# A change to a kernel

A Trainium2 kernel in raw Bass. Each change is traced through the code before it is run; then its result is given, and at the end why.

## The inputs

From the reference program:

~~~python
D_MODEL = 1024
BATCH = 1
SEQ = 256
DEPTH = 2
MEM_LEN = 256
HEAD_DIM = 64
ROPE_THETA = 500000.0
ROPE_DIM = HEAD_DIM // 4
NORM_EPS = 1e-5
POOL_WINDOWS = (2, 4, 8, 16)
POOL_GROUPS = 4
POOL_GROUP_DIM = D_MODEL // 16
POOL_DIM = POOL_GROUPS * POOL_GROUP_DIM
MOBA_HEADS = (D_MODEL - POOL_DIM) // HEAD_DIM
MOBA_DIM = MOBA_HEADS * HEAD_DIM
MOBA_BLOCK = 256
MOBA_TOPK = 3
MOBA_QC = 16
AB_IN = POOL_DIM + 3 * MOBA_DIM
NSA_HEADS = D_MODEL // HEAD_DIM
NSA_GROUPS = 4
NSA_HPG = NSA_HEADS // NSA_GROUPS
NSA_KV_DIM = NSA_GROUPS * HEAD_DIM
CMP_LEN = 32
CMP_STRIDE = 16
CMP_HIDDEN = 4 * HEAD_DIM
SLC_BLOCK = 64
SLC_TOPN = 16
WINDOW = 512
NSA_QC = 32
FORCE_SCORE = 1e4
C_IN = NSA_HEADS * HEAD_DIM + 6 * NSA_KV_DIM + 3 * NSA_HEADS
XA_HEADS = 4
XA_DIM = XA_HEADS * HEAD_DIM
D_FF = 2816
N_EXPERTS = 8
TOP_K = 2
D_FF_EXPERT = 3584
N_EVEN = (DEPTH + 1) // 2
N_ODD = DEPTH // 2
kernel_name = 'hybrid_pool_moba_nsa_moe_decoder'
~~~

The reference program's inputs, by name, type and shape:

~~~text
x: float32 [1, 256, 1024]
mem: float32 [1, 256, 1024]
positions: int32 [256]
norm_g: float32 [2, 3, 1024]
mem_g: float32 [1024]
final_g: float32 [1024]
w_in_ab: float32 [1, 1024, 2560]
pool_w: float32 [1, 4, 64, 64]
pool_scale: float32 [1, 256]
w_out_ab: float32 [1, 1024, 1024]
ffn_w_gate: float32 [1, 1024, 2816]
ffn_w_up: float32 [1, 1024, 2816]
ffn_w_down: float32 [1, 2816, 1024]
w_in_c: float32 [1, 1024, 2608]
cmp_pe_k: float32 [1, 32, 64]
cmp_pe_v: float32 [1, 32, 64]
cmp_k_w1: float32 [1, 2048, 256]
cmp_k_w2: float32 [1, 256, 64]
cmp_v_w1: float32 [1, 2048, 256]
cmp_v_w2: float32 [1, 256, 64]
w_out_c: float32 [1, 1024, 1024]
router_w: float32 [1, 1024, 8]
moe_w_gate: float32 [1, 8, 1024, 3584]
moe_w_up: float32 [1, 8, 1024, 3584]
moe_w_down: float32 [1, 8, 3584, 1024]
xa_wq: float32 [2, 1024, 256]
xa_wkv: float32 [2, 1024, 512]
xa_wo: float32 [2, 256, 1024]
~~~

## The kernel

This version passes the check below. Parts that the changes do not touch are left out, as marked.

~~~python
import math
from contextlib import ExitStack, contextmanager
import numpy as np
import concourse.bass as bass
from concourse import mybir
F32 = mybir.dt.float32
F32R = mybir.dt.float32r
BF16 = mybir.dt.bfloat16
I32 = mybir.dt.int32
U32 = mybir.dt.uint32
ALU = mybir.AluOpType
ACT = mybir.ActivationFunctionType
AX = mybir.AxisListType.X
P = 128
D = 1024
S = 256
TT = S // P
KD = D // P
DH = 64
# ... lines 20 to 24 left out
POOL = 256
MOBA = D - POOL
MOBA_UNITS = MOBA // 256
GROUPS = 4
CMP_LEN, CMP_STRIDE = 32, 16
GELU_CUBE, GELU_IN = 0.044715, math.sqrt(2.0 / math.pi)
NCMP = (S - CMP_LEN) // CMP_STRIDE + 1
CMP_HID = 256
KV = 256
C_IN = D + 6 * KV + 48
FF = 2816
FSTEP = 256
# ... lines 37 to 39 left out
ESTEP = 512
# ... lines 41 to 54 left out
DV = DH + 1
QA0, KA0, VA0 = POOL, POOL + MOBA, POOL + 2 * MOBA
KC0, VC0, KS0 = D, D + KV, D + 2 * KV
VS0 = D + 3 * KV
VW0 = VS0 + GROUPS * DV
KW0 = VW0 + GROUPS * DV
# ... lines 61 to 63 left out
class Tally:
    def __init__(self):
        self.n, self.i, self.per = {}, None, {}
    def value(self, sem):
        n = self.n.get(sem.name, 0)
        per = self.per.get(sem.name, 0)
        return n if self.i is None or not per else self.i * per + n
    def next(self, sem, k=1):
        self.n[sem.name] = self.n.get(sem.name, 0) + k
        return self.value(sem)
    @contextmanager
    def loop(self, eng, start, count, per):
        before = dict(self.n)
# ... lines 77 to 86 left out
        got = {s: self.n[s] - before.get(s, 0) for s in self.n if self.n[s] - before.get(s, 0)}
# ... lines 88 to 92 left out
def build(nc, x, mem, positions, norm_g, mem_g, final_g, w_in_ab, pool_w, pool_scale, w_out_ab,
# ... lines 94 to 97 left out
    with ctx:
        def sb(name, shape, dt=F32):
            return ctx.enter_context(nc.sbuf_tensor(name, shape, dt))
        def sem(name):
            return ctx.enter_context(nc.semaphore(name))
        def align(name, into, to=ALIGN, off=0):
            short = (off - (nc.sbuf_base + 31) // 32 * 32) % to
            if short:
                into.enter_context(nc.sbuf_tensor(name, [P, short // 4], F32))
# ... lines 107 to 109 left out
        in_ring.enter_context(nc.sbuf_tensor("to_mem_lo", [P, MEM_LO_SLOT * SLOT + SLOT // 2], F32))
        mem_lo = in_ring.enter_context(nc.sbuf_tensor("mem_lo", [P, KD, S], F32R))
        in_ring.enter_context(nc.sbuf_tensor("to_mem_hi", [P, (MEM_HI_SLOT - MEM_LO_SLOT - 1) * SLOT + SLOT // 2], F32))
# ... lines 113 to 126 left out
        band = sb("band", [P, 4, TT, S])
        before = sb("before", [P, P], BF16)
# ... lines 129 to 155 left out
        rms = sb("rms", [P, TT])
        rstd = sb("rstd", [P, TT])
        first_table = sb("first_table", [P, 1])
# ... lines 159 to 165 stand in the diff
        cmx = sb("cmx", [P, 4, 32])
        top = sb("top", [P, TT, 8])
        topi = sb("topi", [P, TT, 8], U32)
# ... lines 169 to 180 left out
        def early(name, shape, dt=F32):
            return trunk.enter_context(nc.sbuf_tensor(name, shape, dt))
# ... lines 183 to 204 left out
        v_heads = u[:, :, VA0:VA0 + 12 * DV].rearrange("p t (h d) -> p t h d", d=DV)
        align("before_attention", trunk)
        attention = ExitStack()
        att = attention.enter_context(nc.sbuf_tensor("att", [P, 6144], F32))
# ... lines 209 to 214 left out
        moba_qT = att[:, 0:1536].rearrange("p (i j s) -> p i j s", i=MOBA_UNITS, j=2)
        moba_kT = att[:, 3072:4608].rearrange("p (i j s) -> p i j s", i=MOBA_UNITS, j=2)
        nsa_probs = [att[:, 4608:6144], att[:, 3072:4608]]
# ... lines 218 to 233 stand in the diff
        x_pT = late[:, 0:2048].rearrange("p (k c) -> p k c", k=4)
        x_qT = u[:, 0, D:D + 512].rearrange("p (j s) -> p j s", j=2)
        x_kT = [kvm[:, layer, :, 0:256] for layer in range(2)]
# ... lines 237 to 260 left out
        ps = ctx.enter_context(nc.psum_tensor("ps", [P, 8, 512], F32))
# ... lines 262 to 268 left out
        act_turn_full, act_turn_done = sem("act_turn_full"), sem("act_turn_done")
        dve_turn_full, dve_turn_done = sem("dve_turn_full"), sem("dve_turn_done")
        scores_ready, nmax_ready, probs_ready = sem("scores_ready"), sem("nmax_ready"), sem("probs_ready")
        two_nmax_ready = sem("two_nmax_ready")
        pv_full, pv_done = sem("pv_full"), sem("pv_done")
        kv_split, X_ready = sem("kv_split"), sem("X_ready")
        mlp_full, hid_ready = sem("mlp_full"), sem("hid_ready")
# ... lines 276 to 281 stand in the diff
        dve_step, act_step = sem("dve_step"), sem("act_step")
        squared, rms_ready, rstd_ready = sem("squared"), sem("rms_ready"), sem("rstd_ready")
        pooled_full, pooled_ready = sem("pooled_full"), sem("pooled_ready")
        down_full = [sem(f"down_full_{tt}") for tt in range(TT)]
        xT_full, hT_hi_ready, hT_lo_ready = sem("xT_full"), sem("hT_hi_ready"), sem("hT_lo_ready")
# ... lines 287 to 292 left out
        gains_loaded = sem("gains_loaded")
# ... lines 294 to 297 left out
        heads_ready = sem("heads_ready")
# ... lines 299 to 363 left out
        FIRST_SLOTS = {ks: (MOE_FIRST + j) % RING for j, ks in enumerate(FIRST_ORDER)}
        LOOP_SLOTS = {ks: (MOE_FIRST + len(FIRST_ORDER) + j) % RING for j, ks in enumerate(LOOP_ORDER)}
        END_SLOT = (MOE_FIRST + len(FIRST_ORDER)) % RING
        FIRST_PARTS = PARTS * len(FIRST_ORDER)
# ... lines 368 to 374 stand in the diff
        def widths(n):
            flat = KD * n
            return [min(span(n), flat - at) for at in range(0, flat, span(n))]
        def by_head(v, d=DH):
# ... lines 379 to 405 left out
        def prob_of(buf, causal_, tt):
            if causal_ and tt == 0:
                return buf[:, 0:512].rearrange("p (c k) -> p c k", c=4)
            at = 512 if causal_ else tt * 1024
            return buf[:, at:at + 1024].rearrange("p (c k) -> p c k", c=4)
        def slot_of(is_causal, k):
            return k if is_causal else (k + 2) % 4
        def home(other, k):
            if other is None:
                return pT[:, k, :]
            return u[:, k, other[0]:other[0] + 512] if k < 2 else u[:, :, other[1]:other[1] + 256]
        def home_block(other, k, c):
            if other is None or k < 2:
                return home(other, k)[:, c * P:(c + 1) * P]
            return u[:, c // 2, other[1] + c % 2 * P:other[1] + (c % 2 + 1) * P]
        def from_bank(bank, dst, n, rows_=P):
            src = ps[0:rows_, bank, 0:n]
            return src.rearrange("p (t c) -> p t c", t=2) if len(dst.shape) == 3 else src
        def blocks_of(causal_):
            return [(tt, kc) for tt in range(TT) for kc in range(TT) if not causal_ or kc <= tt]
# ... lines 426 to 428 left out
        def y_rows(m):
            k = m // 2 * 4 + m % 2
            return slice(k, k + 3, 2)
# ... lines 432 to 535 left out
        def _(pool):
            steps = [0]
            def step(ins):
                ins.then_inc(pool_step, 1)
                steps[0] += 1
                pool.wait_ge(pool_step, steps[0])
# ... lines 542 to 582 left out
            pool.nop().then_inc(consts_ready, 1)
            pool.wait_ge(pv_done, 2)
            for rounds_ in range(NE - 1, 2 * NE - 1, TT):
# ... lines 586 to 592 stand in the diff
            def fetch(round_):
                pool.dma_start(row_of[:, :], row_table[bass.ds(round_ * P, P), :]).then_inc(row_of_loaded, 16)
# ... lines 595 to 637 left out
        def _(pe):
# ... lines 639 to 769 left out
            def y_turn(blocks, bank=5):
                pe.wait_ge(heads_ready, t.next(heads_ready))
                if bank == 5:
                    bank_free(dve_turn_full, dve_turn_done)
                else:
                    pe.wait_ge(probs_ready, 2 * scores.k)
                for j, blk in enumerate(blocks):
                    mm = pe.transpose(ps[:, bank, j * P:(j + 1) * P], blk, ident[:, :])
                mm.then_inc(xT_full, 1)
                t.next(xT_full)
# ... lines 780 to 791 left out
            def pairs_of(cols):
                return [u[:, tt, c:c + P] for c in cols for tt in range(TT)]
            def scores(q_of, k_of, is_causal, between=None, q_stands=None, tts=range(TT)):
# ... lines 795 to 797 left out
                for tt in tts:
# ... lines 799 to 801 left out
                    if a:
                        pe.wait_ge(probs_ready, 2 * a - 1 + tt)
                    for j in range(2):
                        if tt == 0 and q_stands is not None:
                            q_stands(j)
                        for par in range(2):
                            mm = pe.matmul(ps[:, 2 * tt + par, j * keys:(j + 1) * keys], q_of(par, j)[:, tt * P:(tt + 1) * P],
                                           k_of(par, j)[:, 0:keys], start=(j == 0), stop=not is_causal, skip_group_check=True)
                    if is_causal:
                        for par in range(2):
                            mm = pe.matmul(ps[:, 2 * tt + par, 0:2 * keys].rearrange("p (h k) -> p h k", h=2)[:, :, keys - P:keys],
                                           identb[:, :], causal[:, :].unsqueeze(1).to_broadcast([P, 2, P]),
# ... lines 814 to 824 stand in the diff
                        turn(blocks, act_turn_full, act_turn_done, 0)
                    elif by_dve(is_causal, tt, kc):
# ... lines 827 to 829 left out
                    of_tile = turn_probs.stand.setdefault((a, tt), {})
# ... lines 831 to 835 left out
            def pv_free(tt):
                if pv_free.last[tt]:
                    pe.wait_ge(pv_done, pv_free.last[tt])
            pv_free.last = [0, 0]
            def weighted(a, to, v_of, is_causal, halfway=None, tts=range(TT), bank_of=lambda tt: 6 + tt):
                blocks = blocks_of(is_causal)
                for tt in tts:
                    for done in (act_turn_done, dve_turn_done):
                        if done in turn_probs.stand[a, tt]:
                            pe.wait_ge(done, turn_probs.stand[a, tt][done])
# ... lines 846 to 853 left out
                    mm.then_inc(pv_full, 1)
                    pv_free.last[tt] = t.next(pv_full)
            def keep_going(bank, n):
                for _ in range(n):
                    pe.matmul(ps[:, bank, :], zeros[:, 0:DH].bitcast(BF16), zeros[:, :].bitcast(BF16), start=True, stop=True,
                              skip_group_check=True)
# ... lines 860 to 866 left out
            def second_v(q, ks, low_half):
# ... lines 868 to 876 left out
                for k in ks:
                    for tt in range(TT):
                        to, at = ps[:, V1_BANK, tt * 256:(tt + 1) * 256], slice(tt * P, (tt + 1) * P)
                        w = slice(k % 4 * 256, (k % 4 + 1) * 256)
                        if low_half:
                            mm = pe.matmul(to, mem_hi[:, k, at], f_w_lo[:, second_v.st, w], start=False, stop=(k == KD - 1),
                                           skip_group_check=True)
                            continue
                        one = pe.matmul(to, mem_hi[:, k, at], f_w_hi[:, second_v.st, w], start=(k == tt == 0), stop=False,
                                        skip_group_check=True)
# ... lines 887 to 1085 left out
            for j, (c0, n) in enumerate(IN_C):
                project(n, fresh if j == 0 else None, between=(lambda: turn_half(xs, 1, x_added(4))) if j == 0 else None,
                        after={0: first_plain_q} if j == 5 else {})
# ... lines 1089 to 1119 left out
            def hidden_turn():
                pe.wait_ge(gelu_ready, 1)
                dve_turn([hid_rows[:, kc * P:(kc + 1) * P] for kc in range(2)])
            def compressed():
                pe.wait_ge(hid_ready, 1)
                bank_free(dve_turn_full, dve_turn_done)
                for at in (0, DH):
                    for kc in range(2):
                        pe.matmul(ps[at:at + DH, 5, 0:GROUPS * NCMP], w2[:, 0, kc, :], hidT[:, 0, kc, :],
                                  start=(kc == 0), stop=(kc == 1))
                for p in range(2):
                    for kc in range(2):
                        mm = pe.matmul(ps[0:8 * NCMP, 5, (p + 1) * DH:(p + 2) * DH], hid_v[:, kc, p, :], w2[:, 1, kc, :],
                                       start=(kc == 0), stop=(kc == 1))
                mm.then_inc(dve_turn_full, 1)
                t.next(dve_turn_full)
            def cmp_scores():
                pe.wait_ge(cmp_kv_ready, 1)
                bank_free(dve_turn_full, dve_turn_done)
                for p in range(2):
                    for hd in range(4):
                        mm = pe.matmul(ps[32 * hd:32 * (hd + 1), 5, p * S:(p + 1) * S], kcmpT[:, p, :],
                                       qcT[2 * p + hd // 2][:, hd % 2, :], start=True, stop=True, skip_group_check=True)
                mm.then_inc(dve_turn_full, 1)
                t.next(dve_turn_full)
            def cmp_back():
                pe.wait_ge(cmp_copied, 1)
                dve_turn([cmp_sT[:, p, tt * P:(tt + 1) * P] for tt in range(TT) for p in range(2)])
            def cmp_turn():
                pe.wait_ge(cmp_probs, 1)
# ... lines 1150 to 1161 stand in the diff
                pe.wait_ge(act_turn_done, q_stand[2 * p + hp])
# ... lines 1163 to 1178 stand in the diff
                act_turn(pairs_of((m * 256, m * 256 + P)))
                q_stand[m] = t.value(act_turn_full)
            def nsa_turn_k(p):
                dve_turn(pairs_of((KS0 + p * P, KW0 + p * P)))
                k_stand[p] = t.value(dve_turn_full)
            nsa_turn_q(0)
# ... lines 1185 to 1187 left out
            x_stands()
            nsa_scores(0, 0)
            hidden(range(7, 10))
# ... lines 1191 to 1268 stand in the diff
            b = 6
            def logits(k0):
# ... lines 1271 to 1318 left out
            def part(terms, bnks, first_, last):
# ... lines 1320 to 1384 left out
            def last_down(c, first_terms):
# ... lines 1386 to 1395 left out
                for q in range(PARTS):
                    pe.wait_ge(lo_ready, lo_at + q + 1)
                    mm = pe.matmul(ps[:, c, :], a_hi[:, q, :], w_lo[:, st[q], at], start=False, stop=(q == PARTS - 1),
                                   skip_group_check=True)
# ... lines 1400 to 1417 left out
        def _(sc_):
            t = Tally()
            def step(ins):
                ins.then_inc(act_step, 1)
                sc_.wait_ge(act_step, t.next(act_step))
            def turned_block(dst, n=512, rows_=P, scale=1.0, bank=4):
                sc_.wait_ge(act_turn_full, t.next(act_turn_full))
                sc_.activation(dst, from_bank(bank, dst, n, rows_), ACT.Copy, scale=scale).then_inc(act_turn_done, 1)
# ... lines 1426 to 1438 left out
            def pair_in(gain, k0, b, hi=hT_hi):
                sc_.wait_ge(xT_full, t.next(xT_full))
# ... lines 1441 to 1446 left out
            def squares(c, of=xs, into=ss):
                if c:
                    sc_.wait_ge(squared, t.value(squared))
                for tt in range(TT):
                    half = of[:, tt, c * 512:(c + 1) * 512]
                    sc_.activation(half if of is mem_x else junk[tt], half, ACT.Square, scale=D ** -0.5,
                                   accum_out=into[:, c, tt:tt + 1]).then_inc(squared, 1)
# ... lines 1454 to 1462 left out
            def take(pieces, by):
                c = t.next(acc_full[0])
                sc_.wait_ge(acc_full[0], c)
# ... lines 1466 to 1472 stand in the diff
                    keys = P if is_causal and tt == 0 else S
                    pr = prob_of(buf, is_causal, tt)
                    if tt or two_first is None:
                        sc_.wait_ge(nmax_ready, 2 * a + tt + 1)
                    else:
                        sc_.wait_ge(two_nmax_ready, two_first)
                    for c in range(4):
                        if tt == 0 and c == 2 and two_first is not None:
# ... lines 1481 to 1487 stand in the diff
                    if not is_causal and (tt, kc) == (0, 1):
                        t.next(act_turn_full)
                    elif not by_dve(is_causal, tt, kc):
                        turned_block(to(slot_of(is_causal, k)), bank=0 if last and tt == kc == 1 else 4)
            def y_high(ks, bank=5):
                sc_.wait_ge(xT_full, t.next(xT_full))
                sc_.activation(hT_hi[:, ks, :], ps[:, bank, :].rearrange("p (k s) -> p k s", k=2), ACT.Copy).then_inc(hT_hi_ready, 1)
            def k_stands(layer):
                sc_.wait_ge(act_turn_full, t.next(act_turn_full))
                sc_.activation(x_kT[layer], ps[:, 4, :].rearrange("p (j s) -> p j s", j=2), ACT.Copy, scale=SCALE).then_inc(act_turn_done, 1)
            def cross(layer, slot, wo_slot):
# ... lines 1499 to 1511 left out
                sc_.activation(x_qT[:, 0, :], ps[:, (c - 1) % 2, 0:S], ACT.Copy).then_inc(acc_free[0], 1)
# ... lines 1513 to 1526 left out
                if layer == 0:
                    sc_.wait_ge(v1_full, 1)
                    for tt in range(TT):
                        to = kvm_v[:, 1, tt, :, 0:DH]
                        sc_.activation(to, like(to, ps[:, V1_BANK, tt * 256:(tt + 1) * 256]), ACT.Copy,
                                       scale=m_rstd[:, tt:tt + 1]).then_inc(v1_taken, 1)
# ... lines 1533 to 1636 left out
            def silus(s):
                for tt in range(TT):
                    sc_.activation(sgate[:, tt * FSTEP:(tt + 1) * FSTEP], ps[:, bank_of(s) + tt, 0:FSTEP], ACT.Silu,
                                   scale=rstd[:, tt:tt + 1]).then_inc(silu_ready, 1)
# ... lines 1641 to 1696 left out
            def gates():
                sc_.wait_ge(acc_free[0], 18)
                sc_.wait_ge(acc_free[1], 18)
                sc_.activation(sg[:, :, :], u[:, :, GL0:GL0 + 48], ACT.Tanh, scale=0.5).then_inc(gates_ready, 1)
# ... lines 1701 to 1703 left out
            def mlp_tanh():
                sc_.wait_ge(cube_ready, 1)
                sc_.activation(hid_rows, hid_cube, ACT.Tanh, scale=GELU_IN).then_inc(tanh_ready, 1)
            def cmp_exps():
                sc_.wait_ge(cmp_shifted, 1)
                sc_.activation(ec[:, :, :, :], sc[:, :, :, :], ACT.Exp).then_inc(cmp_exp, 1)
# ... lines 1710 to 1718 stand in the diff
                turned_block(pcT[:, :, :].rearrange("p g s -> p (g s)"), rows_=8 * NCMP)
            def out_high(q):
                if q == 0:
                    t.next(weights_ready[(MID_FIRST + len(IN_C)) % RING], 16)
                    t.next(weights_ready[(MID_FIRST + len(IN_C) + 1) % RING], 16)
                    arrived(MOE_FIRST - 4)
                high(MOE_FIRST - 4, q)
            nsa_q(0)
            take(c_pieces(5, 0), rstd[:, 0:1])
            nsa_exps(0, 0)
            nsa_q(3)
# ... lines 1730 to 1777 stand in the diff
                high(MOE_FIRST - 3, q)
            cross(1, MOE_FIRST - 2, MOE_FIRST - 1)
            for half in range(2):
                sc_.wait_ge(xT_full, t.value(xT_full) + 1)
                t.next(xT_full, 2)
# ... lines 1783 to 1788 left out
            def gap_tanh():
                sc_.activation(first_table[:, :], eps[:, :], ACT.Silu)
                sc_.wait_ge(gap_ready, t.next(gap_ready))
                sc_.activation(gap[:, 1, :], gap[:, 0, :], ACT.Tanh, scale=0.5).then_inc(gap_half_tanh, 1)
# ... lines 1793 to 1803 left out
            def scale_tokens(tt):
                sc_.wait_ge(tokens_gained, tt + 1)
                sc_.activation(h[:, tt, :], h[:, tt, :], ACT.Copy, scale=rstd[:, tt:tt + 1]).then_inc(tokens_ready, 1)
# ... lines 1807 to 1875 left out
        def _(ve):
            t = Tally()
            def step(ins):
                ins.then_inc(dve_step, 1)
                ve.wait_ge(dve_step, t.next(dve_step))
            def turned_block(dst, n=512, scale=None):
                ve.wait_ge(dve_turn_full, t.next(dve_turn_full))
                if scale is None:
                    ins = ve.tensor_copy(dst, from_bank(5, dst, n))
                else:
                    ins = ve.tensor_scalar(dst, from_bank(5, dst, n), scale, None, ALU.mult)
                ins.then_inc(dve_turn_done, 1)
# ... lines 1888 to 1921 left out
            def add_x(tt, c, full, n):
                part = xs[:, tt, c * 512:(c + 1) * 512]
# ... lines 1924 to 1941 left out
            def heads_stand():
                ve.wait_ge(dve_step, t.value(dve_step))
                ve.nop().then_inc(heads_ready, 1)
            def tops(a, is_causal, by=None, between=None, tts=range(TT)):
                for tt in tts:
# ... lines 1947 to 1951 left out
                    if by is not None and tt == 0:
                        for par, stands in enumerate((two_nmax_ready, nmax_ready)):
                            two = mine[:, 2 * par:2 * par + 2]
                            step(ve.tensor_reduce(two, ps[:, par, :].rearrange("p (j k) -> p j k", j=2), AX, ALU.max, negate=True))
                            ve.tensor_scalar(two, two, by[:, 0:1], None, ALU.mult).then_inc(stands, 1)
# ... lines 1957 to 1964 left out
            def turn_probs(to, is_causal, layer=None):
                for k, (tt, kc) in enumerate(blocks_of(is_causal)):
                    if by_dve(is_causal, tt, kc):
                        turned_block(to(slot_of(is_causal, k)))
                    elif not is_causal and tt == 0:
                        ve.wait_ge(act_turn_full, x_turned[layer])
                        ve.tensor_copy(to(slot_of(is_causal, k)), ps[:, 4, :]).then_inc(act_turn_done, 1)
            def y_low(ks, bank=5):
                t.next(xT_full)
# ... lines 1974 to 2002 stand in the diff
                r = [rt[:, j, :, 0:n, :] for j in range(4)]
                ve.tensor_tensor(r[0], lo, c, ALU.mult)
# ... lines 2005 to 2011 left out
            def cross(layer, slot, wo_slot):
# ... lines 2013 to 2019 left out
                if layer == 0:
                    ve.wait_ge(dve_turn_full, t.next(dve_turn_full))
                    ve.tensor_scalar(x_kT[1], from_bank(7, x_kT[1], 512), SCALE, None, ALU.mult).then_inc(dve_turn_done, 1)
# ... lines 2023 to 2025 left out
                ve.tensor_copy(x_qT[:, 1, :], ps[:, b, 0:S]).then_inc(acc_free[1], 1)
# ... lines 2027 to 2032 left out
                def y_lows(tt):
                    ve.wait_ge(hT_hi_ready, t.next(hT_hi_ready))
                    t.next(xT_full)
                    ve.tensor_tensor(hT_lo[:, 6:8, tt * P:(tt + 1) * P], ps[:, 4 + tt, 0:2 * P].rearrange("p (k s) -> p k s", k=2),
                                     hT_hi[:, 6:8, tt * P:(tt + 1) * P].bitcast(F32), ALU.subtract).then_inc(hT_lo_ready, 1)
# ... lines 2038 to 2252 left out
            def turned_hidden():
                ve.wait_ge(dve_turn_full, t.next(dve_turn_full))
                got = ps[:, 5, 0:2 * P].rearrange("p (k v g n) -> p k v g n", k=2, v=2, g=GROUPS)[:, :, :, :, 0:NCMP]
# ... lines 2256 to 2264 left out
            def compressed():
                ve.wait_ge(dve_turn_full, t.next(dve_turn_full))
                for par in range(2):
                    half = slice(par * DH, (par + 1) * DH)
                    ve.tensor_copy(kcmpT[half, :, par * NCMP:(par + 1) * NCMP],
                                   ps[half, 5, 0:GROUPS * NCMP].rearrange("p (m b n) -> p m b n", m=2, b=2)[:, :, par, :])
                for p in range(2):
                    ins = ve.tensor_tensor(vbd[:, p], ps[0:8 * NCMP, 5, (p + 1) * DH:(p + 2) * DH].unsqueeze(1).to_broadcast([8 * NCMP, 8, DH]),
                                           of_head[0:8 * NCMP, :].unsqueeze(2).to_broadcast([8 * NCMP, 8, DH]), ALU.mult)
                step(ins)
                ve.nop().then_inc(dve_turn_done, 1)
                ve.nop().then_inc(cmp_kv_ready, 1)
            def cmp_copy():
                ve.wait_ge(dve_turn_full, t.next(dve_turn_full))
                ve.tensor_copy(cmp_sT[:, :, :].rearrange("p g s -> p (g s)"), ps[:, 5, :]).then_inc(dve_turn_done, 1)
                ve.wait_ge(dve_turn_done, t.value(dve_turn_full))
                ve.nop().then_inc(cmp_copied, 1)
            def cmp_add():
# ... lines 2283 to 2290 left out
                ins.then_inc(dve_turn_done, 1)
                ve.wait_ge(dve_turn_done, t.value(dve_turn_full))
            def cmp_shift():
# ... lines 2294 to 2296 left out
                ve.tensor_tensor(flat, flat, cmx[:, 0, :].unsqueeze(2).to_broadcast([P, 32, NCMP]), ALU.subtract).then_inc(cmp_shifted, 1)
            sgv = sg[:, :, :].rearrange("p t (h b) -> p t h b", b=3)
            def cmp_weigh():
# ... lines 2300 to 2303 left out
                step(ve.reciprocal(cmx[:, 2, :], cmx[:, 1, :]))
                step(ve.tensor_tensor(cmx[:, 3, :].rearrange("p (t h) -> p t h", t=TT),
                                      cmx[:, 2, :].rearrange("p (t h) -> p t h", t=TT), sgv[:, :, :, 0], ALU.mult))
                ve.tensor_tensor(flat, flat, cmx[:, 3, :].unsqueeze(2).to_broadcast([P, 32, NCMP]), ALU.mult).then_inc(cmp_probs, 1)
# ... lines 2308 to 2332 stand in the diff
            nsa_k(1)
# ... lines 2334 to 2401 stand in the diff
            add_both(0, low.ended)
            low(MOE_FIRST - 3, 2)
            low(MOE_FIRST - 3, 3)
            parts = cross(1, MOE_FIRST - 2, MOE_FIRST - 1)
            for half in range(2):
                ve.wait_ge(xT_full, t.next(xT_full, 2))
# ... lines 2408 to 2424 left out
            ve.tensor_tensor(member[:, :, :], hot[:, 0], hot[:, 1], ALU.add).then_inc(members_ready, 1)
# ... lines 2426 to 2551 left out
def kernel(**inputs):
# ... lines 2553 to 2558 left out
    for name in _INS:
        a = _np.ascontiguousarray(inputs[name])
        arrays[f"in_{name}"] = a
        args.append(nc.dram_tensor(f"in_{name}", a.shape, _mybir.dt.from_np(a.dtype), kind="ExternalInput").ap())
# ... lines 2563 to 2566 left out
~~~

## The check

Each version is built for the chip and then run in the instruction-level simulator with its race detector on. The run must end, and the outputs must be finite and agree with the reference within bounds. A version can fail by a data race, a semaphore race, a deadlock, NaN or inf, wrong values, a read of memory that it has not written, or a refusal by the build. The simulator fills memory that was never written with NaN and refuses most reads of bytes that still belong to an earlier tile.

## Change 1, to the kernel above

~~~diff
--- before.py
+++ after.py
@@ -159,7 +159,8 @@
         m_ss, m_rstd = sb("m_ss", [P, 2, TT]), sb("m_rstd", [P, TT])
         nmax = sb("nmax", [P, 2, 8])
         rinv = sb("rinv", [P, 8])
-        coef = sb("coef", [P, 8])
+        coef = sb("coef", [P, 2, 8])
+        sums = sb("sums", [P, 2, 8])
         sg = sb("sg", [P, TT, 48])
         kcmpT = sb("kcmpT", [P, 2, 32])
         hidT = sb("hidT", [P, 2, 2, GROUPS * NCMP])
@@ -218,16 +219,14 @@
         nsa_qT = att[:, 0:2048].rearrange("p (m j s) -> p m j s", m=4, j=2)
         nsa_kT = att[:, 2048:3072].rearrange("p (g b s) -> p g b s", g=2, b=2)
         pT = flat_band[:, 0:1536].rearrange("p (k c) -> p k c", k=3)
-        MOBA_OTHER, NSA_OTHER = (KA0, KA0 + 512), (VC0, KW0)
-        NSA_Y = (5, 1, 3, 5)
-        IN_OTHER, FRESH = (5, 7), (0, 2, 4, 6)
+        MOBA_OTHER = (KA0, KA0 + 512)
+        NSA_UNITS = 8
+        NSA_Y = (6, 7, 6, 7)
         pcT = flat_band[0:8 * NCMP, 1536:2048].rearrange("p (g s) -> p g s", g=2)
         X = flat_band[:, :].rearrange("p (v f g n j) -> p v f g n j", v=2, f=2, g=GROUPS, n=16)
         late = h[:, :, :].rearrange("p t d -> p (t d)")
         vbd = late[0:8 * NCMP, 1024:2048].rearrange("p (g h d) -> p g h d", g=2, h=8)
         rt_c = first_kv[:, 0:1024].rearrange("p (j t h r) -> p j t h r", j=4, t=TT, h=16)
-        branch = [late[:, 512:1024].rearrange("p (t b j d) -> p t b j d", t=TT, b=2, j=2),
-                  u[:, :, KC0:KC0 + KV].rearrange("p t (b j d) -> p t b j d", b=2, j=2)]
         qcT = [hT[:, 0:2, :], late[:, 0:512].rearrange("p (j s) -> p j s", j=2),
                u[:, :, KC0:KC0 + KV], u[:, :, VC0:VC0 + KV]]
         x_probs = hT[:, :, :].rearrange("p a s -> p (a s)")
@@ -276,6 +275,7 @@
         mlp_squared, cube_ready, tanh_ready, gelu_ready = (sem("mlp_squared"), sem("cube_ready"), sem("tanh_ready"),
                                                            sem("gelu_ready"))
         roped = sem("roped")
+        coef_ready, probs_scaled, nsa_weighed = sem("coef_ready"), sem("probs_scaled"), sem("nsa_weighed")
         v1_full, v1_taken = sem("v1_full"), sem("v1_taken")
         cmp_kv_ready = sem("cmp_kv_ready")
         cmp_copied, cmp_shifted, cmp_exp, cmp_probs = sem("cmp_copied"), sem("cmp_shifted"), sem("cmp_exp"), sem("cmp_probs")
@@ -368,7 +368,7 @@
         NPARTS = PARTS * len(LOOP_ORDER)
         SLOT_LOADS = {w: 16 * len(LOOP_ORDER) // RING for w in weights_ready}
         head_loads, mid_loads, trunk_loads = {}, {}, {}
-        x_pv_bank = {}
+        x_pv_bank, nsa_last_turn = {}, []
         x_turned = {}
         def span(n):
             return min(KD, PART // n) * n
@@ -586,7 +586,13 @@
                 pool.dma_start(results[rounds_ * P:(rounds_ + TT) * P, :], x[0]).then_inc(results_filled, 16)
             pool.dma_start(row_table.rearrange("(r s) c -> r (s c)", s=P),
                            zeros[0:2 * NE, 0:P].bitcast(U32)).then_inc(table_cleared, 16)
-            pool.wait_ge(pv_done, 2 * (MOBA_UNITS + 1 + 2 + 8))
+            for a in range(NSA_UNITS):
+                for tt in range(TT):
+                    pr = prob_of(nsa_probs[a % 2], True, tt)
+                    pool.wait_ge(coef_ready, 2 * a + tt + 1)
+                    pool.tensor_tensor(pr, pr, coef[:, a % 2, 4 * tt:4 * tt + 4].unsqueeze(2).to_broadcast(list(pr.shape)),
+                                       ALU.mult).then_inc(probs_scaled, 1)
+            pool.wait_ge(nsa_weighed, 1)
             pool.dma_start(moe_g, norm_g[1, 2].partition_broadcast(P)).then_inc(gains_loaded, 16)
             pool.dma_start(fin_g, final_g.partition_broadcast(P)).then_inc(gains_loaded, 16)
             t = Tally()
@@ -814,11 +820,14 @@
                                            start=False, stop=True, skip_group_check=True)
                     mm.then_inc(scores_ready, 1)
             scores.k = 0
-            def turn_probs(a, buf, is_causal, between=None, only=None, last=False):
+            def turn_probs(a, buf, is_causal, between=None, only=None, last=False, scaled=None):
                 for tt, kc in blocks_of(is_causal)[slice(0, None) if only is None else only]:
                     if between is not None and (tt, kc) == (1, 0):
                         between()
-                    pe.wait_ge(probs_ready, 2 * a + tt + 1)
+                    if scaled is None:
+                        pe.wait_ge(probs_ready, 2 * a + tt + 1)
+                    else:
+                        pe.wait_ge(probs_scaled, 2 * scaled + tt + 1)
                     pr = prob_of(buf, is_causal, tt)
                     blocks = [pr[:, c, kc * P:(kc + 1) * P] for c in range(4)]
                     if last and tt == kc == 1:
@@ -1150,12 +1159,18 @@
                 act_turn([ec[:, tt, 8 * p:8 * (p + 1), :].rearrange("p h n -> p (h n)") for p in range(2) for tt in range(TT)],
                          8 * NCMP)
                 cmp_turn.stand = t.value(act_turn_full)
-            def cmp_weighted(p, tt):
+            def y_stands(m):
+                mm = y_stands.last
+                mm.then_inc(xT_full, 1)
+                y_stands.at[m] = y_turn.stand = t.next(xT_full)
+            y_stands.at = {}
+            def cmp_weighted(m):
                 pe.wait_ge(act_turn_done, cmp_turn.stand)
-                pv_free(tt)
-                pe.matmul(ps[:, 6 + tt, :], pcT[:, p, tt * P:(tt + 1) * P],
-                          vbd[:, p, :, :].rearrange("p h d -> p (h d)"), start=True, stop=True).then_inc(pv_full, 1)
-                pv_free.last[tt] = t.next(pv_full)
+                p, hp = m // 2, m % 2
+                for par in range(2):
+                    y_stands.last = pe.matmul(ps[:, NSA_Y[m], par * S:(par + 1) * S],
+                                              vbd[:, p, 4 * par + 2 * hp:4 * par + 2 * hp + 2, :].rearrange("p h d -> p (h d)"),
+                                              pcT[:, p, :], start=False, stop=False, skip_group_check=True)
             nsa = scores.k
             def nsa_scores(a, tt):
                 p, hp, br = a // 4, a // 2 % 2, a % 2
@@ -1163,16 +1178,24 @@
                 pe.wait_ge(dve_turn_done, k_stand[p])
                 scores(lambda par, j: nsa_qT[half_of(par), 2 * p + hp, j, :], lambda par, j: nsa_kT[half_of(par), p, br, :], True, tts=[tt])
             def nsa_weighted(a, tt):
-                p, br = a // 4, a % 2
-                if a == 0 and tt == 1:
-                    pe.wait_ge(gelu_ready, 1)
-                weighted(nsa + a, lambda k, c: home_block(NSA_OTHER if a in IN_OTHER else None, k, c),
-                         lambda par, j, kc: v_heads[:, kc, 4 * br + 2 * p + par, :], True, tts=[tt])
+                p, m, br = a // 4, a // 2, a % 2
+                for done in (act_turn_done, dve_turn_done):
+                    if done in turn_probs.stand[nsa + a, tt]:
+                        pe.wait_ge(done, turn_probs.stand[nsa + a, tt][done])
+                if tt == br == 0 and m >= 2:
+                    pe.wait_ge(hT_lo_ready, y_stands.at[m - 2])
+                for k, (at, kc) in enumerate(blocks_of(True)):
+                    if at != tt:
+                        continue
+                    for par in range(2):
+                        for j in range(2):
+                            half = slice(j * DH, (j + 1) * DH)
+                            y_stands.last = pe.matmul(ps[half, NSA_Y[m], par * S + tt * P:par * S + (tt + 1) * P],
+                                                      v_heads[:, kc, 4 * br + 2 * p + par, 0:DH],
+                                                      home_block(None, k, 2 * par + j), start=(tt == br == par == 0), stop=False,
+                                                      skip_group_check=True)
             def nsa_probs_turn(a, k):
-                turn_probs(nsa + a, nsa_probs[a % 2], True, only=slice(k, k + 1), last=a == 7)
-            def nsa_y(m):
-                at = m // 2 * 512 + m % 2 * P
-                y_turn(pairs_of((at, at + 256)), bank=NSA_Y[m])
+                turn_probs(nsa + a, nsa_probs[a % 2], True, only=slice(k, k + 1), scaled=a)
             pe.wait_ge(roped, 2)
             q_stand, k_stand = {}, {}
             def nsa_turn_q(m):
@@ -1191,78 +1214,80 @@
             nsa_scores(0, 1)
             nsa_turn_q(3)
             hidden(range(10, 16))
+            nsa_scores(1, 0)
             nsa_probs_turn(0, 0)
-            nsa_scores(1, 0)
+            nsa_turn_q(1)
+            nsa_scores(1, 1)
+            hidden_turn()
+            nsa_scores(2, 0)
             nsa_probs_turn(0, 1)
             nsa_probs_turn(0, 2)
-            nsa_scores(1, 1)
-            nsa_turn_q(1)
+            nsa_scores(2, 1)
             nsa_weighted(0, 0)
-            hidden_turn()
+            compressed()
+            nsa_probs_turn(1, 0)
             nsa_weighted(0, 1)
-            nsa_scores(2, 0)
-            nsa_probs_turn(1, 0)
-            compressed()
-            nsa_scores(2, 1)
+            nsa_turn_q(2)
+            nsa_scores(3, 0)
+            nsa_probs_turn(1, 1)
+            nsa_probs_turn(1, 2)
+            nsa_scores(3, 1)
+            cmp_scores()
             nsa_weighted(1, 0)
-            nsa_probs_turn(1, 2)
-            nsa_probs_turn(1, 1)
-            nsa_scores(3, 0)
-            nsa_turn_q(2)
-            cmp_scores()
+            nsa_probs_turn(2, 0)
             nsa_weighted(1, 1)
-            nsa_probs_turn(2, 2)
-            nsa_probs_turn(2, 1)
-            nsa_scores(3, 1)
-            nsa_probs_turn(2, 0)
             cmp_back()
             nsa_scores(4, 0)
-            nsa_weighted(2, 1)
+            nsa_probs_turn(2, 1)
+            nsa_probs_turn(2, 2)
             nsa_scores(4, 1)
-            nsa_probs_turn(3, 2)
-            nsa_probs_turn(3, 1)
             nsa_weighted(2, 0)
             nsa_probs_turn(3, 0)
+            nsa_weighted(2, 1)
             nsa_scores(5, 0)
+            nsa_probs_turn(3, 1)
+            nsa_probs_turn(3, 2)
+            nsa_scores(5, 1)
+            nsa_weighted(3, 0)
+            cmp_turn()
             nsa_weighted(3, 1)
+            nsa_probs_turn(4, 0)
+            cmp_weighted(0)
+            y_stands(0)
+            cmp_weighted(1)
+            y_stands(1)
+            nsa_scores(6, 0)
+            nsa_probs_turn(4, 1)
             nsa_probs_turn(4, 2)
-            nsa_scores(5, 1)
-            cmp_turn()
-            nsa_weighted(3, 0)
-            nsa_probs_turn(4, 1)
-            nsa_probs_turn(4, 0)
-            cmp_weighted(0, 1)
-            nsa_scores(6, 0)
+            nsa_scores(6, 1)
             nsa_weighted(4, 0)
             nsa_probs_turn(5, 0)
-            nsa_scores(6, 1)
             nsa_weighted(4, 1)
-            cmp_weighted(0, 0)
+            nsa_scores(7, 0)
+            nsa_probs_turn(5, 1)
             nsa_probs_turn(5, 2)
-            nsa_probs_turn(5, 1)
-            nsa_scores(7, 0)
+            nsa_scores(7, 1)
+            nsa_weighted(5, 0)
             nsa_probs_turn(6, 0)
-            nsa_scores(7, 1)
+            nsa_weighted(5, 1)
+            cmp_weighted(2)
             nsa_probs_turn(6, 1)
-            nsa_weighted(5, 0)
-            nsa_weighted(5, 1)
             nsa_probs_turn(6, 2)
-            nsa_y(0)
             nsa_weighted(6, 0)
             nsa_probs_turn(7, 0)
             nsa_weighted(6, 1)
-            cmp_weighted(1, 0)
+            cmp_weighted(3)
+            y_stands(2)
             nsa_probs_turn(7, 1)
             nsa_probs_turn(7, 2)
-            cmp_weighted(1, 1)
-            nsa_y(1)
+            nsa_last_turn.append(t.value(act_turn_full))
             nsa_weighted(7, 0)
             nsa_weighted(7, 1)
-            nsa_y(2)
+            y_stands(3)
+            pe.nop().then_inc(nsa_weighed, 1)
             pe.wait_ge(probs_ready, 2 * scores.k)
             y = t.value(xT_full)
-            project(512, needs=[(hT_lo_ready, y - 1), (hT_lo_ready, y - 1), (hT_lo_ready, y + 1), (hT_lo_ready, y + 1)],
-                    after={0: lambda: nsa_y(3)})
+            project(512, needs=[(hT_lo_ready, y - 2), (hT_lo_ready, y - 2), (hT_lo_ready, y), (hT_lo_ready, y)])
             fresh = t.value(xT_full)
             project(512, after={1: lambda: turn_half(xs, 0, x_before)})
             cross(1, fresh)
@@ -1466,7 +1491,7 @@
                 for dst, c0, c1 in pieces:
                     ins = sc_.activation(dst, like(dst, ps[:, (c - 1) % 2, c0:c1]), ACT.Copy, scale=by)
                 ins.then_inc(acc_free[0], 1)
-            def exps(a, buf, is_causal, between=None, scale=None, two_first=None, tts=range(TT)):
+            def exps(a, buf, is_causal, between=None, scale=None, two_first=None, tts=range(TT), into=None):
                 for tt in tts:
                     if tt and between is not None:
                         between()
@@ -1481,7 +1506,8 @@
                             sc_.wait_ge(nmax_ready, 2 * a + 1)
                         ins = sc_.activation(pr[:, c, :], ps[:, 2 * tt + c // 2, c % 2 * keys:(c % 2 + 1) * keys], ACT.Exp,
                                              bias=nmax[:, a % 2, 4 * tt + c:4 * tt + c + 1],
-                                             scale=1.0 if scale is None else scale[:, tt:tt + 1])
+                                             scale=1.0 if scale is None else scale[:, tt:tt + 1],
+                                             accum_out=None if into is None else into[:, 4 * tt + c:4 * tt + c + 1])
                     ins.then_inc(probs_ready, 1)
             def turn_probs(to, is_causal, last=False):
                 for k, (tt, kc) in enumerate(blocks_of(is_causal)):
@@ -1710,9 +1736,9 @@
             def nsa_q(m):
                 turned_block(nsa_qT[:, m, :, :].rearrange("p j s -> p (j s)"), scale=SCALE)
             def nsa_exps(a, tt):
-                exps(4 + a, nsa_probs[a % 2], True, tts=[tt])
+                exps(4 + a, nsa_probs[a % 2], True, tts=[tt], into=sums[:, a % 2, :] if tt else None)
             def nsa_block(a, k):
-                turned_block(home(NSA_OTHER if a in IN_OTHER else None, k), bank=0 if (a, k) == (7, 2) else 4)
+                turned_block(home(None, k))
             def nsa_y_high(m):
                 y_high(y_rows(m), NSA_Y[m])
             def cmp_block():
@@ -1730,48 +1756,48 @@
             gates()
             nsa_exps(0, 1)
             mlp_square()
+            mlp_tanh()
+            nsa_exps(1, 0)
             nsa_block(0, 0)
-            mlp_tanh()
+            nsa_q(1)
+            nsa_exps(1, 1)
+            nsa_exps(2, 0)
             nsa_block(0, 2)
-            nsa_q(1)
-            nsa_exps(1, 0)
-            nsa_exps(1, 1)
+            nsa_exps(2, 1)
             nsa_block(1, 0)
-            nsa_exps(2, 0)
-            nsa_block(1, 2)
-            nsa_exps(2, 1)
             nsa_q(2)
             nsa_exps(3, 0)
-            nsa_block(2, 2)
+            nsa_block(1, 2)
             nsa_exps(3, 1)
             nsa_block(2, 0)
             nsa_exps(4, 0)
+            nsa_block(2, 2)
+            nsa_exps(4, 1)
+            cmp_exps()
+            nsa_block(3, 0)
+            nsa_exps(5, 0)
             nsa_block(3, 2)
-            cmp_exps()
-            nsa_exps(4, 1)
-            nsa_block(3, 0)
+            nsa_exps(5, 1)
+            cmp_block()
+            nsa_block(4, 0)
+            nsa_y_high(0)
+            nsa_y_high(1)
+            nsa_exps(6, 0)
             nsa_block(4, 2)
-            cmp_block()
-            nsa_exps(5, 0)
-            nsa_block(4, 0)
-            nsa_exps(5, 1)
+            nsa_exps(6, 1)
             nsa_block(5, 0)
-            nsa_exps(6, 0)
-            nsa_exps(6, 1)
+            nsa_exps(7, 0)
             nsa_block(5, 2)
-            nsa_exps(7, 0)
+            nsa_exps(7, 1)
             nsa_block(6, 0)
             nsa_block(6, 2)
-            nsa_y_high(0)
-            nsa_exps(7, 1)
+            out_high(0)
             nsa_block(7, 0)
+            nsa_y_high(2)
             nsa_block(7, 2)
-            out_high(0)
-            nsa_y_high(1)
-            nsa_y_high(2)
             out_high(1)
+            nsa_y_high(3)
             out_high(2)
-            y_high(y_rows(3))
             high(MOE_FIRST - 4, 3)
             arrived(MOE_FIRST - 3)
             for q in range(4):
@@ -1974,29 +2000,19 @@
                 ve.wait_ge(hT_hi_ready, t.next(hT_hi_ready))
                 ve.tensor_tensor(hT_lo[:, ks, :], ps[:, bank, :].rearrange("p (k s) -> p k s", k=2),
                                  hT_hi[:, ks, :].bitcast(F32), ALU.subtract).then_inc(hT_lo_ready, 1)
-            def weighted(dst_of, gate_of=None, fresh=False, each=None, tts=range(TT), part=0, banks=(6, 7)):
+            def weighted(dst_of, each=None, tts=range(TT), banks=(6, 7)):
                 for tt in tts:
                     ve.wait_ge(pv_full, t.next(pv_full))
                     got = by_head(ps[:, banks[tt], 0:4 * DV], DV)
                     by = rinv[:, 4 * tt:4 * tt + 4]
                     step(ve.reciprocal(by, got[:, :, DH]))
-                    if gate_of is not None:
-                        now = coef[:, 4 * tt:4 * tt + 4]
-                        step(ve.tensor_tensor(now.rearrange("p (b j) -> p b j", b=2), by.rearrange("p (b j) -> p b j", b=2),
-                                              gate_of(tt), ALU.mult))
-                        by = now
                     by = by.rearrange("p (b j) -> p b j", b=2).unsqueeze(3).to_broadcast([P, 2, 2, DH])
                     got = got[:, :, 0:DH].rearrange("p (b j) d -> p b j d", b=2)
-                    if gate_of is None or fresh:
-                        ve.tensor_tensor(dst_of(tt), got, by, ALU.mult).then_inc(pv_done, 1)
-                        ve.wait_ge(pv_done, t.value(pv_full))
-                        if each is not None:
-                            ve.nop().then_inc(heads_ready, 1)
-                            each(tt)
-                    else:
-                        ve.tensor_tensor(branch[part][:, tt], got, by, ALU.mult).then_inc(pv_done, 1)
-                        ve.wait_ge(pv_done, t.value(pv_full))
-                        step(ve.tensor_tensor(dst_of(tt), dst_of(tt), branch[part][:, tt], ALU.add))
+                    ve.tensor_tensor(dst_of(tt), got, by, ALU.mult).then_inc(pv_done, 1)
+                    ve.wait_ge(pv_done, t.value(pv_full))
+                    if each is not None:
+                        ve.nop().then_inc(heads_ready, 1)
+                        each(tt)
             def rotate(rt, lo, hi, out_lo, out_hi, n):
                 c = cos[:, :, :].unsqueeze(2).to_broadcast([P, TT, n, HALF])
                 s = sin[:, :, :].unsqueeze(2).to_broadcast([P, TT, n, HALF])
@@ -2308,25 +2324,19 @@
             def nsa_top(a, tt):
                 tops(4 + a, True, tts=[tt])
             def nsa_block(a):
-                turned_block(home(NSA_OTHER if a in IN_OTHER else None, 1))
+                turned_block(home(None, 1))
             def nsa_y_low(m):
                 y_low(y_rows(m), NSA_Y[m])
-            def nsa_result(a, tt):
+            def weigh(a, tt):
                 p, hp, br = a // 4, a // 2 % 2, a % 2
-                def dst(tt):
-                    return u[:, tt, p * 512:(p + 1) * 512].rearrange("p (b h d) -> p b h d", b=2, h=4)[:, :, 2 * hp:2 * hp + 2, :]
-                def gate_of(tt):
-                    return sgv[:, tt, 8 * p:8 * p + 8, 1 + br].rearrange("p (b h) -> p b h", b=2)[:, :, 2 * hp:2 * hp + 2]
-                weighted(dst, gate_of, fresh=(br == 0 and a in FRESH), tts=[tt], part=p)
-            def cmp_result(p, tt):
-                ve.wait_ge(pv_full, t.next(pv_full))
-                at = u[:, tt, p * 512:(p + 1) * 512]
-                if p and 4 not in FRESH:
-                    ins = ve.tensor_copy(at, ps[:, 6 + tt, :])
-                else:
-                    ins = ve.tensor_tensor(at, at, ps[:, 6 + tt, :], ALU.add)
-                ins.then_inc(pv_done, 1)
-                ve.wait_ge(pv_done, t.value(pv_full))
+                total, by = sums[:, a % 2, 4 * tt:4 * tt + 4], coef[:, a % 2, 4 * tt:4 * tt + 4]
+                ve.wait_ge(probs_ready, 2 * (4 + a) + tt + 1)
+                if tt == 0:
+                    step(ve.tensor_reduce(total, prob_of(nsa_probs[a % 2], True, 0), AX, ALU.add))
+                step(ve.reciprocal(total, total))
+                gate = sgv[:, tt, 8 * p:8 * p + 8, 1 + br].rearrange("p (b h) -> p b h", b=2)[:, :, 2 * hp:2 * hp + 2]
+                ve.tensor_tensor(by.rearrange("p (b j) -> p b j", b=2), total.rearrange("p (b j) -> p b j", b=2), gate,
+                                 ALU.mult).then_inc(coef_ready, 1)
             nsa_k(0)
             take(c_pieces(5, 1), rstd[:, 1:2], in_parts)
             others(len(IN_C))
@@ -2334,68 +2344,60 @@
             nsa_top(0, 0)
             nsa_top(0, 1)
             gates()
+            weigh(0, 0)
             mlp_cube()
             nsa_top(1, 0)
             mlp_gelu()
-            nsa_block(0)
+            weigh(0, 1)
             nsa_top(1, 1)
             turned_hidden()
-            nsa_result(0, 0)
-            nsa_result(0, 1)
+            weigh(1, 0)
             nsa_top(2, 0)
+            weigh(1, 1)
+            nsa_block(0)
+            nsa_top(2, 1)
             compressed()
-            nsa_top(2, 1)
+            weigh(2, 0)
+            nsa_top(3, 0)
+            weigh(2, 1)
             nsa_block(1)
-            nsa_result(1, 0)
+            nsa_top(3, 1)
             cmp_copy()
-            nsa_top(3, 0)
-            nsa_result(1, 1)
-            nsa_block(2)
-            nsa_top(3, 1)
+            weigh(3, 0)
             cmp_add()
             nsa_top(4, 0)
+            weigh(3, 1)
+            nsa_block(2)
+            nsa_top(4, 1)
             cmp_shift()
-            nsa_result(2, 1)
-            nsa_top(4, 1)
+            weigh(4, 0)
+            nsa_top(5, 0)
+            weigh(4, 1)
             nsa_block(3)
-            nsa_result(2, 0)
+            nsa_top(5, 1)
             cmp_weigh()
-            nsa_result(3, 1)
-            nsa_top(5, 0)
-            nsa_top(5, 1)
-            nsa_result(3, 0)
+            weigh(5, 0)
+            nsa_y_low(0)
+            nsa_y_low(1)
+            nsa_top(6, 0)
+            weigh(5, 1)
             nsa_block(4)
-            cmp_result(0, 1)
-            nsa_top(6, 0)
-            nsa_result(4, 0)
             nsa_top(6, 1)
-            nsa_result(4, 1)
-            cmp_result(0, 0)
-            heads_stand()
-            heads_stand()
+            weigh(6, 0)
+            nsa_top(7, 0)
+            weigh(6, 1)
             nsa_block(5)
-            nsa_top(7, 0)
             nsa_top(7, 1)
+            weigh(7, 0)
+            weigh(7, 1)
             nsa_block(6)
-            nsa_result(5, 0)
-            nsa_result(5, 1)
-            nsa_result(6, 0)
-            nsa_y_low(0)
-            nsa_result(6, 1)
-            cmp_result(1, 0)
             nsa_block(7)
-            cmp_result(1, 1)
-            heads_stand()
-            ve.wait_ge(act_turn_full, 35)
+            nsa_y_low(2)
+            ve.wait_ge(act_turn_full, nsa_last_turn[0])
             low(MOE_FIRST - 4, 0)
-            nsa_y_low(1)
-            nsa_result(7, 0)
-            nsa_result(7, 1)
-            heads_stand()
-            nsa_y_low(2)
             low(MOE_FIRST - 4, 1)
+            nsa_y_low(3)
             low(MOE_FIRST - 4, 2)
-            y_low(y_rows(3))
             low(MOE_FIRST - 4, 3)
             low(MOE_FIRST - 3, 0)
             low(MOE_FIRST - 3, 1)
~~~

### Trace

1. Hunks in order.
   - `coef` becomes [P,2,8]; `sums` is added.
   - `NSA_Y=(6,7,6,7)`; `branch` and `NSA_OTHER` go.
   - Semaphores `coef_ready`, `probs_scaled`, `nsa_weighed` are added, with list `nsa_last_turn`.
   - Pool scales probabilities, then waits `nsa_weighed` before the `moe_g`/`fin_g` loads, where it waited `pv_done`.
   - PE `turn_probs` may wait `probs_scaled`.
   - PE accumulates y transposed in banks 6 and 7 (`nsa_weighted`, `cmp_weighted`, `y_stands`) in a new order; `needs` shifts.
   - ACT `exps` takes `accum_out`; its order changes.
   - DVE loses gated `weighted` and results, gains `weigh`; its order changes.

2. Sums and coefficients. Who writes `sums` before `weigh` reads it? For tt=0, `step(ve.tensor_reduce(total, ...))`; for tt=1, four ACT activations write one column each, before `ins.then_inc(probs_ready, 1)`, and ScalarE is a strict FIFO. `weigh(a,tt)` waits `probs_ready` at 2(4+a)+tt+1: 9 and 10 for a=0, 23 and 24 for a=7. Four earlier units account for the 8. Reduce and reciprocal each pass through `step`, so the DVE read-after-write is waited for.

3. Pool waits `coef_ready` 2a+tt+1: 1, 2, then 7 for (3,0), then 16. DVE calls `weigh` in order (0,0),(0,1),(1,0)...(7,1), so counts match. The operands are SBUF, legal on Pool; coefficient views broadcast to [P,4,128] or [P,4,256]. The tt=0 reduce has finished reading before Pool rewrites that block.

4. Can ACT overwrite probabilities too soon? `nsa_exps(2,0)` follows `nsa_block(0,0)`, whose transposes waited `probs_scaled` 1. `nsa_exps(2,1)` follows `nsa_block(0,2)`; PE issued (0,1) before (0,2), and matmuls complete in order. The same holds for units 3 to 7: (5,0) after block (3,0), (7,1) after block (5,2). The chain also protects `coef[a%2]` and `sums[a%2]`, since Pool's read precedes the transposes.

5. Does `pT` keep its data until read? Turn (1,0) follows weighted (0,0); turns (1,1),(1,2) follow weighted (0,1). Mid: (4,0) follows weighted (3,0), and (4,1) follows (3,1). Last: (7,0) follows (6,0); (7,1) follows (6,1). Each PE readiness wait uses the recorded turn counts, so the three slots suffice.

6. Turn queues. After q0 and q3, PE's ACT turns are (0,0), q1, (0,2), (1,0), q2, (1,2), (2,0), (2,2), (3,0), (3,2), cmp, then k=0,2 of units 4 to 7; ACT consumes exactly that. DVE turns are hidden, (0,1), compressed, (1,1), cmp scores, cmp back, (2,1) onward; DVE consumes block 0, `compressed`, block 1, `cmp_copy`, `cmp_add`, block 2 likewise. A cycle at the start? Scores (1,0) now precede turn (0,0), ACT does exps (1,0) before block (0,0), and DVE does `weigh(0,0)` before top (1,0). None needs a later item. No deadlock shows.

7. PSUM accumulation. `start=(tt == br == par == 0)` is true for j=0 and j=1 at the first block. Rows 0-63 and 64-127 are different quadrants, so both bit sets clear once. The Trainium skill's PSUM page states that later flagless writes overwrite where bits are clear and add where set; par=1 and tt=1 first overwrite, kc=1 and branch 1 add. `cmp_weighted` then adds [128,256] per par from 120 rows. Its heads 4par+2hp+j agree with `y_rows` chunks k and k+2. `stop` has no bit effect.

8. Bank reuse. Weighted (4,0) waits `hT_lo_ready` at `y_stands.at[0]`; (6,0) waits at[1]; DVE's low read follows ACT's high read. Is the removed `gelu_ready` wait needed for bank 7? Its first new writer is weighted (2,0), after `hidden_turn()`, which waits `gelu_ready`. Closed. `heads_ready` loses four increments and four consumptions. `needs` y-2 and y name m=1 and m=3.

9. ACT now runs `out_high(0)` before `nsa_block(7,0)`; the destination of `high` and the load that feeds it are left out, so this stays open without counting as a fault. `nsa_last_turn[0]` is filled by PE's builder before DVE's reads it, and it covers turn (7,2).

10. The replaced Pool gate. Old: `pool.wait_ge(pv_done, 2 * (MOBA_UNITS + 1 + 2 + 8))`, satisfied by DVE instructions that had consumed the finished products. New: `pe.nop().then_inc(nsa_weighed, 1)`, after `nsa_weighted(7, 1)` and `y_stands(3)`. Does this increment imply those matmuls completed? The PSUM page says no: a nop is a sequencer instruction, prior instructions need only have been dispatched, and its increment is not a completion signal. No wait stands between; `xT_full` is on the last matmul, but PE does not wait for it there.

11. Compare neighbours. DVE's `cmp_copied` nop is preceded by a wait on `dve_turn_done`, `heads_stand` by a wait on `dve_step`, and Pool's `step` by its own wait. This PE nop has no completion wait. Pool then issues `pool.dma_start(moe_g, ...)` and `fin_g`, while weighted (7,1) may still be reading `pT` slots 1, 2 and `v_heads`. Where `moe_g` and `fin_g` lie is left out. The old gate at the last product, kept in purpose under the name `nsa_weighed`, suggests bytes the attention phase frees, but the overlap cannot be proved from the printed lines.

12. Weighing. Arithmetic, turn counts, `pT` and probability reuse and bank reuse all close. The one access whose stated guard fails is the gain load behind an early nop: if its destination overlaps the last matmul inputs, nothing orders read and write, and the detector should report it before any value check. The forecast is a data race, moderately held because the destination is unseen.

Verdict before the run: it fails with a data race (chance of passing: 45 in 100).

### Result

The version failed with a data race.

~~~text
RaceCondition: Single-core race (core 0)
WRITE(band) without proper synchronization with prior op READ(band) which is PE instruction #2404, but this WRITE is only synchronized with PE instructions through #2403. The current op is SDMA packets on SWDGE queue 0 (qPoolDynamic) engines 0,1,2,3,4,5,6,7,8,9,10,11,12,13,14,15 (#5 on engine 0).
Prior Instruction I-3265 :  PE Matmult wait:S[act_turn_done]>=34 out=[dt.float32@ps_set+3584:[[4096, 64], [1, 128]]] in=[dt.float32@band_set:[[2048, 128], [1, 128]], dt.float32@u_set+2182:[[5232, 128], [1, 64]]] start_tensor_calc=False stop_tensor_calc=False tile_size=(128, 64) tile_position=(0, 0) 
Current Instruction I-611 :  PL DMACopy wait:S[nsa_weighed]>=1 out=[dt.float32@band_set:[[2048, 128], [1, 1024]]] in=[dt.float32@in_norm_g_set+5120:[[0, 128], [1, 1024]]] queue=qPoolDynamic mode=Copy oob_is_err=True cce_op=AluOpType.bypass single_packet=False ant_dge_precooked=False  update:S[gains_loaded]+=16
~~~

## Trying a fix

Step 10 found it: the nop's `nsa_weighed` increment releases I-611 ordered only through PE #2403. #2404, I-3265, is `nsa_weighted(7, 0)` reading `pT` slot 0 at `band` offset 0 into bank 7. The nop must wait for `xT_full` from the last matmul.

~~~diff
--- before.py
+++ after.py
@@ -1285,4 +1285,5 @@
             nsa_weighted(7, 1)
             y_stands(3)
+            pe.wait_ge(xT_full, t.value(xT_full))
             pe.nop().then_inc(nsa_weighed, 1)
             pe.wait_ge(probs_ready, 2 * scores.k)
~~~

`y_stands(3)` puts its `xT_full` increment on the last matmul of (7,1), and matmuls complete in order, so the waited nop covers #2404 and every later read of `band`. The wait adds no increment and needs only earlier PE work, so no count shifts and no cycle arises. The remaining risk is whatever the first race hid: the output projection, cross attention, or values of the transposed accumulation. That leaves passing likely, not certain. Chance of passing: 82 in 100.

The patched version passed the check.

The run confirms that the patched version passes every part of the check; it was not run on a chip. The patch cures the fault: the increment now follows completion of the last product. PE can no longer issue `project` while those products drain. The forecast's "every later read of `band`" holds for the reads that PE issues before the nop; whether PE reads `band` after it, the printed lines do not show.

## Why change 1 failed

The deciding rule is the Trainium skill's PSUM page, which step 10 cites: a nop's increment waits only for the dispatch of earlier matmuls. Before the change, `pool.wait_ge(pv_done, 2 * (MOBA_UNITS + 1 + 2 + 8))` counted DVE instructions that had consumed the finished products, so the reads of `pT` were over. By the same page a chip has the hazard too; whether DMA latency hides it was not run.

The trace in hindsight. The forecast was right; steps 10 and 11 decided it. Step 11 named `nsa_weighted(7, 1)` on slots 1 and 2, and its read of slot 1 is exposed as well; the message blames an earlier read, in `nsa_weighted(7, 0)` on slot 0. The result settles the doubt of steps 11 and 12: `moe_g` lies in `band`, over `pT` slots 0 and 1. That destination was left out, so the overlap rested on a guess. Step 9's destination of `high` stays unprinted; the patched version keeps that order and passes.

To carry over. When an increment must mean that an engine's compute work is complete, check that it sits on the last instruction of that work or on a later compute instruction of the same engine, on a drain, or on a nop behind a drain or a wait for that completion: a trailing nop by itself says only that the earlier instructions were dispatched.
